# A change to a kernel

A Trainium2 kernel in raw Bass. Each change is traced through the code before it is run; then its result is given, and at the end why.

## The inputs

From the reference program:

~~~python
D_MODEL = 1024
BATCH = 1
SEQ = 1024
DEPTH = 2
DEC_BATCH = 1
DEC_SEQ = 32
PAST_LEN = 512
CHUNK = 64
HEAD_DIM = 64
MIX_WIDTH = D_MODEL
A_WIDTH = MIX_WIDTH // 2
N_HEADS_A = A_WIDTH // HEAD_DIM
N_KV_A = 2
GROUP_A = N_HEADS_A // N_KV_A
KV_WIDTH_A = N_KV_A * HEAD_DIM
WINDOW = 128
WINDOW_CHUNKS = WINDOW // CHUNK
SWA_CACHE = min(WINDOW, PAST_LEN)
ROPE_THETA = 10000.0
R_WIDTH = MIX_WIDTH - A_WIDTH
N_HEADS_R = R_WIDTH // HEAD_DIM
DECAY_LORA = max(32, int(round(1.8 * D_MODEL ** 0.5 / 32)) * 32)
AAA_LORA = max(32, int(round(1.8 * D_MODEL ** 0.5 / 32)) * 32)
GATE_LORA = max(32, int(round(0.6 * D_MODEL ** 0.8 / 32)) * 32)
RWKV_PROJ = 3 * R_WIDTH + DECAY_LORA + AAA_LORA + GATE_LORA
GN_EPS = 6.4e-4
IN_COLS = A_WIDTH + 2 * KV_WIDTH_A + RWKV_PROJ
MEM_LEN = 256
MEM_HEADS = 4
MEM_HEAD_DIM = 128
MEM_WIDTH = MEM_HEADS * MEM_HEAD_DIM
D_FF = -(-8 * D_MODEL // (3 * 256)) * 256
RMS_EPS = 1e-6
NEG_INF = -1e30
N_NORMS = 7
~~~

The reference program's inputs, by name, type and shape:

~~~text
x_prompt: float32 [1, 1024, 1024]
mem_prompt: float32 [1, 256, 1024]
x_sample: float32 [1, 32, 1024]
cache_swa_k: float32 [2, 1, 128, 2, 64]
cache_swa_v: float32 [2, 1, 128, 2, 64]
cache_mem_k: float32 [2, 1, 256, 4, 128]
cache_mem_v: float32 [2, 1, 256, 4, 128]
state_rwkv: float32 [2, 1, 8, 64, 64]
state_shift: float32 [2, 1, 1, 1824]
norm_gains: float32 [2, 7, 1024]
w_in: float32 [2, 1024, 2592]
attn_sink: float32 [2, 8]
shift_mu: float32 [2, 1824]
rwkv_vecs: float32 [2, 6, 512]
rwkv_rk: float32 [2, 8, 64]
rwkv_w2: float32 [2, 64, 512]
rwkv_a2: float32 [2, 64, 512]
rwkv_g2: float32 [2, 160, 512]
w_out: float32 [2, 1024, 1024]
w_mem_q: float32 [2, 1024, 512]
w_mem_kv: float32 [2, 1024, 1024]
w_mem_o: float32 [2, 512, 1024]
w_gate_up: float32 [2, 1024, 5632]
w_down: float32 [2, 2816, 1024]
~~~

## The kernel

This version passes the check below. Parts that the changes do not touch are left out, as marked.

~~~python
from contextlib import ExitStack
import numpy as np
import concourse.bass as bass
from concourse import mybir
F32 = mybir.dt.float32
F32R = mybir.dt.float32r
ALU = mybir.AluOpType
ACT = mybir.ActivationFunctionType
AX = mybir.AxisListType
P = 128
D_MODEL, SEQ, DEC_SEQ, DEPTH, PAST_LEN = 1024, 1024, 32, 2, 512
T = SEQ + DEC_SEQ
CH = 3
CW = T // CH
DB = D_MODEL // P
HEAD, CHUNK, WINDOW = 64, 64, 128
# ... lines 17 to 27 left out
TILES = SEQ // P
# ... lines 29 to 33 left out
C_ID, C_PERM, C_MEAN, C_BD, C_BDM, C_CEN = (i * P for i in range(6))
# ... lines 35 to 38 left out
C_AE = 16 * P
C_AO = C_AE + 4 * 256
C_EPS = C_AO + 256
C_COLS = C_EPS + 2
def constants():
# ... lines 44 to 61 left out
    for it in range(4):
        at = C_AE + it * 256
# ... lines 64 to 79 left out
def build(nc, io, ctx):
    def sb(name, shape, dt=F32):
        return ctx.enter_context(nc.sbuf_tensor(name, shape, dt))
    R1 = sb("R1", [P, DB, T])
    R2 = sb("R2", [P, DB, T])
    HH, HL = sb("HH", [P, DB, T], F32R), sb("HL", [P, DB, T], F32R)
    GH, GL = sb("GH", [P, 2, T], F32R), sb("GL", [P, 2, T], F32R)
    TMP = sb("TMP", [P, 3, T])
    WRAW = sb("WRAW", [P, 2, 1024])
    WH, WL = sb("WH", [P, 2, 1024], F32R), sb("WL", [P, 2, 1024], F32R)
    CST = sb("CST", [P, C_COLS])
# ... lines 91 to 93 left out
    ST = sb("ST", [P, 64])
    EC = sb("EC", [P, 40])
    AUX = sb("AUX", [P, 1088])
    PS = ctx.enter_context(nc.psum_tensor("PS", [P, 8 * 512], F32))
# ... lines 98 to 102 left out
    def S(name):
        if name.endswith("_psum"):
            name = "product_for_vector" if name in for_vector else "product_for_scalar"
        if name not in sems:
            sems[name] = ctx.enter_context(nc.semaphore(name))
        return sems[name]
    def give(e, *names):
        for name in names:
            e.sem_inc(S(name), 1)
    def bank(b, a=0, z=512):
# ... lines 113 to 123 left out
    def cst(at, w=P):
        return CST[:, at:at + w]
    ident, perm, mean = cst(C_ID), cst(C_PERM), cst(C_MEAN)
# ... lines 127 to 132 left out
    RT = r1tail[:, 0:768].rearrange("p (a t) -> p a t", t=P)
    SC = r2flat[:, 3 * T:3 * T + 2048].rearrange("p (h k) -> p h k", h=8)
    PT = tflat[:, 0:2048].rearrange("p (h k q) -> p h k q", h=8, k=2)
    RU = TMP[:, 2, 0:768].rearrange("p (a t) -> p a t", t=P)
    VST = TMP[:, 2, 768:896]
    KCR = TMP[:, 2, 896:1024]
    QR = R2[:, 5, 0:512].rearrange("p (a t) -> p a t", t=P)
    KR = R2[:, 5, 512:1024].rearrange("p (v s t) -> p v s t", v=2, s=2)
    VT = AUX[:, 0:256].rearrange("p (s t) -> p s t", s=2)
    OT = AUX[:, 256:768].rearrange("p (a t) -> p a t", t=P)
    KO = AUX[:, 768:896]
    COS, SIN = R2[:, 6, :], R2[:, 7, :]
# ... lines 145 to 174 left out
    HS = [0, 2, 4, 6, 1, 3, 5, 7]
    DOWN_BANKS = [6, 7, 0, 1, 2, 3, 4, 5]
    block = ctx.enter_context(nc.Block())
    def w_block(w, l, c0, cols=P, kb=DB):
        return w[bass.ds(l, 1)].rearrange("a (k p) n -> p (a k) n", p=P)[:, 0:kb, bass.ds(c0, cols)]
    @block.sync
    def _(e):
        def weight(slot, src, view=None):
# ... lines 183 to 188 left out
        def stream(w, l, pairs, c0=0):
# ... lines 190 to 192 left out
        with e.Fori(0, DEPTH) as l:
# ... lines 194 to 210 left out
            with e.Fori(0, PAIRS) as j:
# ... lines 212 to 214 left out
                e.sem_inc(S("w_free1"), -1)
                lw = WRAW[:, 1, :]
                parts = ((lw[0:64, 0:P], io["rwkv_w2"][bass.ds(l, 1)]), (lw[64:128, 0:P], io["rwkv_a2"][bass.ds(l, 1)]),
# ... lines 218 to 239 left out
    def _(e):
# ... lines 241 to 253 left out
            e.sem_inc(S("xin_free"), -1)
# ... lines 255 to 268 left out
        with e.Fori(0, DEPTH) as l:
# ... lines 270 to 298 left out
            move(COS, io["long"][0])
            move(SIN, io["long"][1])
            moved(2)
            give(e, "cos_ready")
            def store_att(n, c0):
                e.wait_ge(S("ot_ready"), 1)
                e.sem_inc(S("ot_ready"), -1)
# ... lines 306 to 313 stand in the diff
                move(lay(okey).rearrange("a b m h d -> (a b m) (h d)"), KO[0:n, :])
                move(lay(oval).rearrange("a b m h d -> (a b m) (h d)"), VT[0:n, slot, :])
                moved(2)
            store_kv(P, 1, "new_swa_k_prompt", "new_swa_v_prompt")
            for v in range(2):
                e.wait_ge(S("kcr_free"), 1)
                e.sem_inc(S("kcr_free"), -1)
                for g in range(2):
                    move(KCR[:, g * HEAD:(g + 1) * HEAD], lay("cache_swa_k").rearrange("a b m h d -> (a b m) h d")[:, v, :])
                moved(2)
                give(e, "kcr_ready")
            e.wait_ge(S("vt_free"), 1)
            e.sem_inc(S("vt_free"), -1)
# ... lines 327 to 332 stand in the diff
            def level_masks(u):
                _, n, tiles, levels = unit(u)
                mask = lambda at: CST[0:n, at:at + n].unsqueeze(1).broadcast_to([n, 2 * tiles, n])
# ... lines 336 to 338 left out
                for s in range(levels):
                    e.wait_ge(S("elt_free"), 1)
                    e.sem_inc(S("elt_free"), -1)
                    e.tensor_tensor(heads(ELF, (s % 2) * 512, n, tiles), lt, mask(C_LV + s * P), ALU.mult).then_inc(S("elt_ready"), 1)
                    if s == 0:
                        e.tensor_tensor(xt, lt, mask(C_NU), ALU.mult).then_inc(S("pool_done"), 1)
                        e.wait_ge(S("pool_done"), 1)
                        e.sem_inc(S("pool_done"), -1)
                        e.tensor_tensor(xt, xt, mask(C_ID), ALU.add).then_inc(S("xt_ready"), 1)
# ... lines 348 to 376 left out
            for g, out in ((0, "new_state_shift_prompt"), (1, "new_state_shift_sample")):
                o = lay(out).rearrange("a b c n -> (a b c) n")
                at = g * 64
# ... lines 380 to 409 left out
    def _(e):
        def claim(*banks):
            for b in banks:
                e.wait_ge(S(f"bank{b}"), 1)
                e.sem_inc(S(f"bank{b}"), -1)
        def transposes(items, b, name, base=0):
            claim(b)
            for n, (src, off) in enumerate(items):
                k, m = src.shape
                ins = e.matmul(PS[0:m, b * 512 + off:b * 512 + off + k], src, CST[0:k, C_ID:C_ID + k],
                               is_transpose=True, start=True, stop=True)
            ins.then_inc(S(name), 1)
# ... lines 422 to 428 left out
        def dense8(slot, b0, name, m=P, n=T, cw=CW, ch=CH):
# ... lines 430 to 482 left out
        with e.Fori(0, DEPTH) as l:
# ... lines 484 to 498 left out
            barrier(e, "pe")
            dense_pair()
            for n in range(8):
# ... lines 502 to 543 stand in the diff
                for v in range(2):
# ... lines 545 to 553 stand in the diff
                e.sem_inc(S("kcr_ready"), -1)
# ... lines 555 to 561 stand in the diff
                t0, n, tiles, _ = unit(u)
                for x in range(tiles):
                    transposes([(R1[:, a, t0 + x * n:t0 + (x + 1) * n], o * P) for o, a in enumerate((0, 2, 3, 4))], x, "tm_psum")
            def scores(u, x):
                t0, n, _, _ = unit(u)
                tok = slice(t0 + x * n, t0 + (x + 1) * n)
                for h in range(2):
                    p = slice(h * HEAD, (h + 1) * HEAD)
                    b = 2 + h - 2 * x
                    claim(b)
                    out = PS[0:n, b * 512:b * 512 + 4 * n].rearrange("p (a t) -> p a t", a=4)
                    e.matmul(out[:, 0:4:3, :], R1[p, 2, tok], R1[p, 0:2, tok], start=True, stop=True)
                    e.matmul(out[:, 1:3, :], R1[p, 3, tok], R1[p, 0:2, tok], start=True, stop=True).then_inc(S("sm_psum"), 1)
            def low(u):
                t0, n, tiles, _ = unit(u)
                for h in range(2):
                    p = slice(h * HEAD, (h + 1) * HEAD)
                    claim(2 + h)
                    for x in range(tiles):
                        tok = slice(t0 + x * n, t0 + (x + 1) * n)
                        at = (2 + h) * 512 + x * n
                        ins = e.matmul(PS[0:n, at:at + n], R1[p, 0, tok], R1[p, 2, tok], start=True, stop=True)
                    ins.then_inc(S("l_psum"), 1)
            def value_parts(u):
# ... lines 586 to 597 left out
                for x in range(tiles):
                    for h in range(2):
                        at = 1536 + x * P + h * HEAD
# ... lines 601 to 603 left out
            def level_left(u, s):
# ... lines 605 to 609 left out
                for x in range(tiles):
                    if s == 0:
                        claim(2 + x)
                    for h in range(2):
                        g, at = 2 * x + h, (2 + x) * 512 + h * n
# ... lines 615 to 637 left out
            def solved(u):
# ... lines 639 to 652 left out
                for x in range(tiles):
                    for h in range(2):
                        at = 1536 + x * P + h * HEAD
# ... lines 656 to 862 left out
    def _(e):
        def copy(dst, src):
            return e.copy(dst, src)
# ... lines 866 to 869 left out
        def evac(slot, dst, m=P, cw=CW, ch=CH, name="dense_psum", b0=None, then=True):
# ... lines 871 to 878 left out
                e.sem_inc(S("act_done"), -1)
# ... lines 880 to 882 left out
        def inverse_root(dst, b0, eps, n=T):
# ... lines 884 to 889 left out
                e.sem_inc(S("act_done"), -1)
                give(e, f"bank{b0 + c}")
            e.activation(dst[:, 0:n], dst[:, 0:n], ACT.Exp, scale=-0.5).then_inc(S("rms_ready"), 1)
        def square(src, s, n=T):
            e.wait_ge(S("sq_free"), 1)
            e.sem_inc(S("sq_free"), -1)
            e.activation(TMP[:, s, 0:n], src, ACT.Square).then_inc(S("sq_ready"), 1)
        def squares(src, n=T):
# ... lines 898 to 902 left out
        def block_squares():
            for b in range(DB):
                e.wait_ge(S("r1_ready"), 1)
                e.sem_inc(S("r1_ready"), -1)
                e.activation(R2[:, b, :], R1[:, b, :], ACT.Square).then_inc(S("r1sq_ready"), 1)
            root_means()
        def highs(src, n=T):
            for b in range(DB):
                e.wait_ge(S("ht_ready"), 1)
                e.sem_inc(S("ht_ready"), -1)
                copy(HH[:, b, 0:n], src(b)[:, 0:n]).then_inc(S("hh_ready"), 1)
# ... lines 914 to 919 left out
        def tokens_in(n, dst):
            e.wait_ge(S("xT_psum"), 1)
            e.sem_inc(S("xT_psum"), -1)
            ins = copy(dst, PS[:, 0:512].rearrange("p (b t) -> p b t", b=4)[:, :, 0:n])
            ins.then_inc(S("act_done"), 1)
            e.wait_ge(S("act_done"), 1)
            e.sem_inc(S("act_done"), -1)
            give(e, "bank0", "xin_act")
        give(e, "sq_free", "sq_free", "ot_free", "elt_free", "elt_free")
        with e.Fori(0, MEM // P) as j:
            tokens_in(P, R1[:, 0:4, bass.ds(j * P, P)])
        e.wait_ge(S("memT_saved_act"), 1)
        e.sem_inc(S("memT_saved_act"), -1)
        with e.Fori(0, TILES) as j:
            tokens_in(P, R1[:, 0:4, bass.ds(j * P, P)])
        tokens_in(DEC_SEQ, R1[:, 0:4, SEQ:T])
# ... lines 936 to 938 left out
        with e.Fori(0, DEPTH) as l:
            e.wait_ge(S("prm_psum"), 1)
            e.sem_inc(S("prm_psum"), -1)
            ins = copy(PRM[:, :], PS[:, 3584:3584 + PRM_ROWS])
            ins.then_inc(S("act_done"), 1)
            e.wait_ge(S("act_done"), 1)
            e.sem_inc(S("act_done"), -1)
            give(e, "bank7", "prm_ready")
# ... lines 947 to 960 left out
                e.sem_inc(S("act_done"), -1)
# ... lines 962 to 971 left out
            def raw(m=P):
                def dst(c):
                    if c < CH - 1:
                        return [(PRAW[0:m, 1 + c * CW:1 + (c + 1) * CW], 0, CW)]
                    w = SEQ - c * CW
                    return [(PRAW[0:m, 1 + c * CW:1 + SEQ], 0, w), (PRAW[0:m, SEQ + 2:T + 2], w, CW)]
                return dst
            for n, (s, m) in enumerate(((1, P), (0, P), (1, 32))):
                e.wait_ge(S("praw_free"), 1)
                e.sem_inc(S("praw_free"), -1)
# ... lines 982 to 987 left out
            e.sem_inc(S("act_done"), -1)
            e.activation(SG1, SG1, ACT.Sigmoid).then_inc(S("act_done"), 1)
            e.wait_ge(S("act_done"), 1)
            e.sem_inc(S("act_done"), -1)
# ... lines 992 to 1031 stand in the diff
                copy(KO[0:n, :], PS[0:n, 0:P]).then_inc(S("act_done"), 1)
# ... lines 1033 to 1041 stand in the diff
                e.wait_ge(S("kc_psum"), 1)
                e.sem_inc(S("kc_psum"), -1)
                copy(KR[:, v, 1, :], PS[:, v * 512:v * 512 + P]).then_inc(S("act_done"), 1)
                e.wait_ge(S("act_done"), 1)
                e.sem_inc(S("act_done"), -1)
                give(e, f"bank{v}")
# ... lines 1048 to 1054 stand in the diff
                _, n, tiles, _ = unit(u)
                for x in range(tiles):
                    e.wait_ge(S("tm_psum"), 1)
                    e.sem_inc(S("tm_psum"), -1)
                    copy(ATM[0:n, x, :], PS[0:n, x * 512:x * 512 + P])
                    copy(bkv(u)[0:n, x, :, :], PS[0:n, x * 512 + P:(x + 1) * 512].rearrange("p (a t) -> p a t", a=3)).then_inc(S("act_done"), 1)
                    e.wait_ge(S("act_done"), 1)
                    e.sem_inc(S("act_done"), -1)
# ... lines 1063 to 1066 left out
                copy(MVS[0:n, 0:tiles, :], PS[0:n, 1536:1536 + tiles * P].rearrange("p (x t) -> p x t", x=tiles)).then_inc(S("act_done"), 1)
                e.wait_ge(S("act_done"), 1)
                e.sem_inc(S("act_done"), -1)
                give(e, "bank3", "mv_ready")
            def levels_left(u):
                _, n, tiles, levels = unit(u)
                for s in range(levels):
                    for x in range(tiles):
# ... lines 1075 to 1079 left out
                        copy(T1F[0:n, w], PS[0:n, (2 + x) * 512:(2 + x) * 512 + 2 * n]).then_inc(S("t1_ready"), 1)
# ... lines 1081 to 1084 left out
                copy(PTS[:, 0:tiles, 0:n], PS[:, 1024:1024 + tiles * n].rearrange("p (x t) -> p x t", x=tiles)).then_inc(S("act_done"), 1)
                e.wait_ge(S("act_done"), 1)
                e.sem_inc(S("act_done"), -1)
# ... lines 1088 to 1090 left out
                copy(QS[0:n, 0:tiles, :], PS[0:n, 1536:1536 + tiles * P].rearrange("p (x t) -> p x t", x=tiles)).then_inc(S("act_done"), 1)
                e.wait_ge(S("act_done"), 1)
                e.sem_inc(S("act_done"), -1)
# ... lines 1094 to 1099 left out
                copy(YY[:, t0:t0 + tiles * n], PS[:, yb * 512:yb * 512 + tiles * n]).then_inc(S("act_done"), 1)
                e.wait_ge(S("act_done"), 1)
                e.sem_inc(S("act_done"), -1)
# ... lines 1103 to 1106 left out
                    e.sem_inc(S("praw_free"), -1)
# ... lines 1108 to 1116 left out
                    e.sem_inc(S("act_done"), -1)
# ... lines 1118 to 1123 left out
                    e.sem_inc(S("act_done"), -1)
# ... lines 1125 to 1130 left out
                    e.sem_inc(S("act_done"), -1)
# ... lines 1132 to 1141 left out
                e.sem_inc(S("act_done"), -1)
# ... lines 1143 to 1160 left out
                    e.sem_inc(S("act_done"), -1)
# ... lines 1162 to 1171 left out
                    e.sem_inc(S("act_done"), -1)
# ... lines 1173 to 1175 left out
                e.sem_inc(S("act_done"), -1)
# ... lines 1177 to 1184 left out
            e.sem_inc(S("act_done"), -1)
# ... lines 1186 to 1212 left out
                    e.sem_inc(S("act_done"), -1)
                    give(e, f"bank{6 + kt}")
                give(e, "ckt_ready")
            def cross(i, n):
# ... lines 1217 to 1219 left out
                for h in range(4):
                    ins = e.activation(CP[0:n, h, :], PS[0:n, h * MEM:(h + 1) * MEM], ACT.Exp, bias=ST[0:n, 4 + h:5 + h], scale=float(P) ** -0.5,
                                       accum_out=ST[0:n, 8 + h:9 + h])
                ins.then_inc(S("act_done"), 1)
                e.wait_ge(S("act_done"), 1)
                e.sem_inc(S("act_done"), -1)
# ... lines 1226 to 1231 left out
                    e.sem_inc(S("act_done"), -1)
# ... lines 1233 to 1261 left out
                        e.sem_inc(S("act_done"), -1)
# ... lines 1263 to 1295 left out
                e.sem_inc(S("act_done"), -1)
# ... lines 1297 to 1303 left out
    def _(e):
# ... lines 1305 to 1307 left out
            e.tensor_tensor(WL[:, slot, :], WRAW[:, slot, :], WH[:, slot, :].bitcast(F32), ALU.subtract).then_inc(S("dve_done"), 1)
            e.wait_ge(S("dve_done"), 1)
            e.sem_inc(S("dve_done"), -1)
# ... lines 1311 to 1318 left out
            e.tensor_tensor(TMP[:, 2, 0:n], TMP[:, 2, 0:n], TMP[:, s, 0:n], ALU.add).then_inc(S("dve_done"), 1)
            e.wait_ge(S("dve_done"), 1)
            e.sem_inc(S("dve_done"), -1)
# ... lines 1322 to 1325 left out
            e.sem_inc(S("dve_done"), -1)
# ... lines 1327 to 1331 left out
        def scaled(dst, src, gain, n=T):
# ... lines 1333 to 1335 left out
        def normed(src, which, t, n=T):
            g = G_AT + which * DB
            scaled(t(0)[:, 0:n], src[:, 0, 0:n], g, n).then_inc(S("ht_ready"), 1)
            for b in range(DB):
                if b < DB - 1:
                    scaled(t(b + 1)[:, 0:n], src[:, b + 1, 0:n], g + b + 1, n).then_inc(S("ht_ready"), 1)
                e.wait_ge(S("hh_ready"), 1)
                e.sem_inc(S("hh_ready"), -1)
                e.tensor_tensor(HL[:, b, 0:n], t(b)[:, 0:n], HH[:, b, 0:n].bitcast(F32), ALU.subtract).then_inc(S("dve_done"), 1)
                e.wait_ge(S("dve_done"), 1)
                e.sem_inc(S("dve_done"), -1)
                give(e, "h_ready")
        def add_normed(which, then=True):
            for b in range(DB):
                scaled(R2[:, b, :], R2[:, b, :], G_AT + which * DB + b).then_inc(S("dve_done"), 1)
                e.wait_ge(S("dve_done"), 1)
                e.sem_inc(S("dve_done"), -1)
                e.tensor_tensor(R1[:, b, :], R1[:, b, :], R2[:, b, :], ALU.add).then_inc(S("dve_done"), 1)
                e.wait_ge(S("dve_done"), 1)
                e.sem_inc(S("dve_done"), -1)
                if then:
                    give(e, "r1_ready")
        def add_and_norm(post, pre):
            add_normed(post)
            e.wait_ge(S("rms_ready"), 1)
            e.sem_inc(S("rms_ready"), -1)
# ... lines 1362 to 1368 stand in the diff
        def tokens_in(n, dst):
            e.wait_ge(S("xT_dve_psum"), 1)
            e.sem_inc(S("xT_dve_psum"), -1)
            e.tensor_copy(dst, PS[:, 512:1024].rearrange("p (b t) -> p b t", b=4)[:, :, 0:n]).then_inc(S("dve_done"), 1)
            e.wait_ge(S("dve_done"), 1)
            e.sem_inc(S("dve_done"), -1)
            give(e, "bank1")
            e.wait_ge(S("xin_act"), 1)
            e.sem_inc(S("xin_act"), -1)
            give(e, "xin_free")
        with e.Fori(0, MEM // P) as j:
            tokens_in(P, R1[:, 4:8, bass.ds(j * P, P)])
# ... lines 1381 to 1389 left out
        with e.Fori(0, DEPTH) as l:
            e.memset(TMP[:, 0, 0:P], 0.0).then_inc(S("dve_done"), 1)
            e.wait_ge(S("dve_done"), 1)
            e.sem_inc(S("dve_done"), -1)
# ... lines 1394 to 1409 left out
            def shifted(dst, mu, sh, m=P):
                e.memset(PRAW[0:m, 0:1], 0.0).then_inc(S("dve_done"), 1)
                e.wait_ge(S("dve_done"), 1)
                e.sem_inc(S("dve_done"), -1)
                e.tensor_copy(PRAW[0:m, SEQ + 1:SEQ + 2], sh).then_inc(S("dve_done"), 1)
                e.wait_ge(S("dve_done"), 1)
                e.sem_inc(S("dve_done"), -1)
                e.wait_ge(S("praw_ready"), 1)
                e.sem_inc(S("praw_ready"), -1)
                e.tensor_tensor(dst[:, 0:SEQ], PRAW[0:m, 0:SEQ], PRAW[0:m, 1:SEQ + 1], ALU.subtract).then_inc(S("dve_done"), 1)
                e.wait_ge(S("dve_done"), 1)
                e.sem_inc(S("dve_done"), -1)
                e.tensor_tensor(dst[:, SEQ:T], PRAW[0:m, SEQ + 1:T + 1], PRAW[0:m, SEQ + 2:T + 2], ALU.subtract).then_inc(S("dve_done"), 1)
                e.wait_ge(S("dve_done"), 1)
                e.sem_inc(S("dve_done"), -1)
                e.scalar_tensor_tensor(out=dst[:, 0:SEQ], in0=dst[:, 0:SEQ], scalar=mu, in1=PRAW[0:m, 1:SEQ + 1], op0=ALU.mult, op1=ALU.add).then_inc(S("dve_done"), 1)
                e.wait_ge(S("dve_done"), 1)
                e.sem_inc(S("dve_done"), -1)
                e.scalar_tensor_tensor(out=dst[:, SEQ:T], in0=dst[:, SEQ:T], scalar=mu, in1=PRAW[0:m, SEQ + 2:T + 2], op0=ALU.mult, op1=ALU.add).then_inc(S("dve_done"), 1)
                e.wait_ge(S("dve_done"), 1)
                e.sem_inc(S("dve_done"), -1)
            def kept(at, m=P):
                for g, col in ((0, SEQ), (16, T + 1)):
                    e.tensor_copy(at(g), PRAW[0:m, col:col + 1]).then_inc(S("dve_done"), 1)
                    e.wait_ge(S("dve_done"), 1)
                    e.sem_inc(S("dve_done"), -1)
                give(e, "praw_free")
            for b, (dst, m) in enumerate(((TWA, P), (SG1, P), (SG2[0:32, :], 32))):
# ... lines 1438 to 1444 left out
            e.memset(KR[:, :, 1, :], 0.0).then_inc(S("dve_done"), 1)
            e.wait_ge(S("dve_done"), 1)
            e.sem_inc(S("dve_done"), -1)
# ... lines 1448 to 1530 stand in the diff
                e.wait_ge(S("sm_psum"), 2)
                e.sem_inc(S("sm_psum"), -2)
                src = PS[0:n, 1024 * (1 - x):1024 * (2 - x)].rearrange("p (h c) -> p h c", h=2)
                dst = LTM[0:n, :].rearrange("p (a c) -> p a c", a=3)[:, :, 0:2 * tiles * n].rearrange("p a (g t) -> p g a t", t=n)
                m3 = CST[0:n, C_M3:C_M3 + 3 * P].rearrange("p (a t) -> p a t", a=3)[:, :, 0:n]
                e.tensor_tensor(dst[:, 2 * x:2 * x + 2, :, :], src[:, :, 0:3 * n].rearrange("p h (a t) -> p h a t", a=3),
                                m3.unsqueeze(1).broadcast_to([n, 2, 3, n]), ALU.mult)
                e.tensor_tensor(heads(tflat, 1536 + (u % 2) * 512, n, tiles)[:, 2 * x:2 * x + 2, :], src[:, :, 3 * n:4 * n],
                                     m3[:, 2, :].unsqueeze(1).broadcast_to([n, 2, n]), ALU.mult).then_inc(S("dve_done"), 1)
                e.wait_ge(S("dve_done"), 1)
                e.sem_inc(S("dve_done"), -1)
                give(e, f"bank{2 - 2 * x}", f"bank{3 - 2 * x}")
                if x == tiles - 1:
                    give(e, "lt_ready", "sm_ready")
            def low(u):
# ... lines 1546 to 1548 left out
                mask = lambda at: CST[0:n, at:at + n].unsqueeze(1).broadcast_to([n, 2 * tiles, n])
                src = PS[0:n, 1024:2048].rearrange("p (h c) -> p h c", h=2)[:, :, 0:tiles * n].rearrange("p h (x t) -> p x h t", x=tiles)
                dst = heads(XXF, 0, n, tiles)
                e.tensor_tensor(dst.rearrange("p (x h) t -> p x h t", h=2), src,
                                     mask(C_NL).rearrange("p (x h) t -> p x h t", h=2), ALU.mult).then_inc(S("dve_done"), 1)
                e.wait_ge(S("dve_done"), 1)
                e.sem_inc(S("dve_done"), -1)
# ... lines 1556 to 1576 left out
                e.tensor_scalar(STMP, SBD, EC[:, ec:ec + 1], None, ALU.mult).then_inc(S("dve_done"), 1)
                e.wait_ge(S("dve_done"), 1)
                e.sem_inc(S("dve_done"), -1)
# ... lines 1580 to 1592 left out
                e.tensor_copy(PC[:, 0:3], PRM[:, bass.ds(MU_AT + j, 9)][:, 0:9:4]).then_inc(S("dve_done"), 1)
                e.wait_ge(S("dve_done"), 1)
                e.sem_inc(S("dve_done"), -1)
                e.tensor_copy(PC[:, 3:9], PRM[:, bass.ds(RV_AT + j, 21)][:, 0:21:4]).then_inc(S("dve_done"), 1)
                e.wait_ge(S("dve_done"), 1)
                e.sem_inc(S("dve_done"), -1)
                e.tensor_copy(PC[:, 9:12], PRM[:, bass.ds(SH_AT + j, 9)][:, 0:9:4]).then_inc(S("dve_done"), 1)
                e.wait_ge(S("dve_done"), 1)
                e.sem_inc(S("dve_done"), -1)
                e.tensor_copy(PC[:, 12:13], PRM[:, bass.ds(RK_AT + j, 1)]).then_inc(S("dve_done"), 1)
                e.wait_ge(S("dve_done"), 1)
                e.sem_inc(S("dve_done"), -1)
                e.tensor_scalar(PC[:, 13:14], PC[:, 6:7], -1.0, 1.0, ALU.mult, ALU.add).then_inc(S("dve_done"), 1)
                e.wait_ge(S("dve_done"), 1)
                e.sem_inc(S("dve_done"), -1)
# ... lines 1608 to 1616 left out
                        e.tensor_copy(LW, WRAW[:, 1, 0:3 * P]).then_inc(S("dve_done"), 1)
                        e.wait_ge(S("dve_done"), 1)
                        e.sem_inc(S("dve_done"), -1)
# ... lines 1620 to 1624 left out
                e.sem_inc(S("dve_done"), -1)
                e.memset(SEG[:, 0:T:CHUNK], 0.0).then_inc(S("dve_done"), 1)
                e.wait_ge(S("dve_done"), 1)
                e.sem_inc(S("dve_done"), -1)
# ... lines 1629 to 1631 left out
                e.tensor_tensor_scan(DD, SEG, DD2, 0.0, ALU.mult, ALU.add).then_inc(S("dve_done"), 1)
                e.wait_ge(S("dve_done"), 1)
                e.sem_inc(S("dve_done"), -1)
                d = DD[:, 0:SEQ].rearrange("p (c t) -> p c t", t=CHUNK)
                e.tensor_copy(ST[:, 0:16], d[:, :, 31]).then_inc(S("dve_done"), 1)
                e.wait_ge(S("dve_done"), 1)
                e.sem_inc(S("dve_done"), -1)
                e.tensor_copy(ST[:, 16:17], DD[:, SEQ + 15:SEQ + 16]).then_inc(S("dve_done"), 1)
                e.wait_ge(S("dve_done"), 1)
                e.sem_inc(S("dve_done"), -1)
                e.tensor_tensor(EC[:, 0:16], d[:, :, 63], ST[:, 0:16], ALU.subtract).then_inc(S("dve_done"), 1)
# ... lines 1643 to 1891 left out
def kernel(**inputs):
# ... lines 1893 to 1897 left out
    for name, a in [(n, inputs[n]) for n in INPUTS] + [("consts", c), ("long", long)]:
        arrays[f"in_{name}"] = np.ascontiguousarray(a)
        io[name] = nc.dram_tensor(f"in_{name}", arrays[f"in_{name}"].shape, F32, kind="ExternalInput").ap()
    for name, shape in OUTPUTS:
        io[name] = nc.dram_tensor(f"out_{name}", shape, F32, kind="ExternalOutput").ap()
# ... lines 1903 to 1905 left out
~~~

## The check

Each version is built for the chip and then run in the instruction-level simulator with its race detector on. The run must end, and the outputs must be finite and agree with the reference within bounds. A version can fail by a data race, a semaphore race, a deadlock, NaN or inf, wrong values, a read of memory that it has not written, or a refusal by the build. The simulator fills memory that was never written with NaN and refuses most reads of bytes that still belong to an earlier tile.

## Change 1, to the kernel above

~~~diff
--- before.py
+++ after.py
@@ -306,8 +306,16 @@
                 move(mix_dram[:, 0:4, bass.ds(c0, n)], OT[:, :, 0:n])
                 moved()
                 give(e, "ot_free")
-            with e.Fori(0, TILES) as i:
+            def rotary(n, c0):
+                tok = bass.ds(c0, n)
+                e.wait_ge(S("rt_free"), 1)
+                e.sem_inc(S("rt_free"), -1)
+                e.tensor_tensor(RT[:, :, 0:n], R1[:, 0:6, tok], COS[:, tok].unsqueeze(1).broadcast_to([P, 6, n]), ALU.mult).then_inc(S("rt_ready"), 1)
+            rotary(P, 0)
+            with e.Fori(0, TILES - 1) as i:
+                rotary(P, i * P + P)
                 store_att(P, i * P)
+            store_att(P, SEQ - P)
             def store_kv(n, slot, okey, oval):
                 e.wait_ge(S("ko_ready"), 1)
                 e.sem_inc(S("ko_ready"), -1)
@@ -327,6 +335,7 @@
             move(VT[:, 1, :], lay("cache_swa_v").rearrange("a b m h d -> (a b m) (h d)"))
             moved()
             give(e, "vcache_ready")
+            rotary(DEC_SEQ, SEQ)
             store_att(DEC_SEQ, SEQ)
             store_kv(DEC_SEQ, 0, "new_swa_k_sample", "new_swa_v_sample")
             barrier(e, "pool")
@@ -502,42 +511,41 @@
                 dense8(n % 2, 3 * (n % 2), "dense_psum")
             e.wait_ge(S("cos_pe"), 1)
             e.sem_inc(S("cos_pe"), -1)
-            def att(i, n, slot, parts):
+            def swapped(i, n):
                 tok = bass.ds(i, n)
-                claim(0, 1)
-                e.matmul(PS[:, 0:4 * n].rearrange("p (a t) -> p a t", a=4), perm, R1[:, 0:4, tok], start=True, stop=True)
-                e.matmul(PS[:, 512:512 + 2 * n].rearrange("p (a t) -> p a t", a=2), perm, R1[:, 4:6, tok], start=True, stop=True).then_inc(S("swap_psum"), 1)
+                claim(5, 6)
+                e.matmul(PS[:, 2560:2560 + 4 * n].rearrange("p (a t) -> p a t", a=4), perm, R1[:, 0:4, tok], start=True, stop=True)
+                e.matmul(PS[:, 3072:3072 + 2 * n].rearrange("p (a t) -> p a t", a=2), perm, R1[:, 4:6, tok], start=True, stop=True).then_inc(S("swap_psum"), 1)
+            def scores(g, n, parts):
+                if g == 0:
+                    e.wait_ge(S("qk_ready"), 1)
+                    e.sem_inc(S("qk_ready"), -1)
+                p = slice(g * HEAD, (g + 1) * HEAD)
+                for q in range(4):
+                    if q % 2 == 0:
+                        claim(2 + q // 2)
+                    for ks, nk, col in parts:
+                        keys = KR[p, q // 2, :, :].rearrange("p s t -> p (s t)") if len(parts) == 1 else KR[p, q // 2, ks, 0:nk]
+                        ins = e.matmul(PS[0:n, 1024 + q * 256 + col:1024 + q * 256 + col + nk], QR[p, q, 0:n], keys, start=True, stop=True)
+                ins.then_inc(S("score_psum"), 1)
+            def values(n):
                 e.wait_ge(S("vst_ready"), 1)
                 e.sem_inc(S("vst_ready"), -1)
-                transposes([(VST[:, 0:n], 0)], 6, "v_psum")
-                e.wait_ge(S("qk_ready"), 1)
-                e.sem_inc(S("qk_ready"), -1)
-                for hs, h in enumerate(HS):
-                    p = (h % 2) * HEAD
-                    if hs % 2 == 0:
-                        claim(2 + hs // 2)
-                    for ks, nk, col in parts:
-                        at = 1024 + hs * 256 + col
-                        ins = e.matmul(PS[0:n, at:at + nk], QR[p:p + HEAD, h // 2, 0:n], KR[p:p + HEAD, h // 4, ks, 0:nk] if not (len(parts) == 1)
-                                       else KR[p:p + HEAD, h // 4, :, :].rearrange("p s t -> p (s t)"), start=True, stop=True)
-                    if hs % 2 == 1:
-                        ins.then_inc(S("score_psum"), 1)
+                transposes([(VST[:, 0:n], 0)], 7, "v_psum")
+            def weighted(g, n, parts):
                 e.wait_ge(S("prob_ready"), 1)
                 e.sem_inc(S("prob_ready"), -1)
                 kparts = [(0, 0, P), (1, P, P)] if len(parts) == 1 else [(ks, col, nk) for ks, nk, col in parts]
-                for g in range(4):
-                    b = (0, 1, 6, 7)[g]
-                    transposes([(SC[0:n, 2 * g + hh, col:col + nk], hh * 256 + kt * P) for hh in range(2)
+                for b in range(2):
+                    transposes([(SC[0:n, 4 * g + 2 * b + hh, col:col + nk], hh * 256 + kt * P) for hh in range(2)
                                 for kt, (ks, col, nk) in enumerate(kparts)], b, "pT_psum")
                 e.wait_ge(S("pT_ready"), 1)
                 e.sem_inc(S("pT_ready"), -1)
-                claim(2)
-                for hs, h in enumerate(HS):
-                    p, kv = (h % 2) * HEAD, h // 4
+                claim(4)
+                for q in range(4):
                     for kt, (ks, col, nk) in enumerate(kparts):
-                        ins = e.matmul(PS[p:p + HEAD, 1024 + (h // 2) * n:1024 + (h // 2) * n + n],
-                                       VT[0:nk, ks, kv * HEAD:(kv + 1) * HEAD], PT[0:nk, hs, kt, 0:n],
-                                       start=(kt == 0), stop=(kt == 1))
+                        ins = e.matmul(PS[g * HEAD:(g + 1) * HEAD, 2048 + q * n:2048 + (q + 1) * n], VT[0:nk, ks, (q // 2) * HEAD:(q // 2 + 1) * HEAD],
+                                       PT[0:nk, 4 * g + q, kt, 0:n], start=(kt == 0), stop=(kt == 1))
                 ins.then_inc(S("o_psum"), 1)
             def keys_out(n, slot):
                 claim(0)
@@ -545,9 +553,24 @@
                     ins = e.matmul(PS[0:n, v * HEAD:(v + 1) * HEAD], KR[0:HEAD, v, slot, 0:n], CST[0:HEAD, C_ID:C_ID + HEAD],
                                    is_transpose=True, start=True, stop=True)
                 ins.then_inc(S("ko_psum"), 1)
-            with e.Fori(0, TILES // 2) as i:
-                for s in range(2):
-                    att((i * 2 + s) * P, P, s, [(0, 256, 0)])
+            both = [(0, 256, 0)]
+            def tile(i, last):
+                if not last:
+                    swapped(i, P)
+                    scores(0, P, both)
+                weighted(0, P, both)
+                if not last:
+                    scores(1, P, both)
+                weighted(1, P, both)
+                if not last:
+                    values(P)
+            swapped(0, P)
+            scores(0, P, both)
+            scores(1, P, both)
+            values(P)
+            with e.Fori(0, TILES - 1) as i:
+                tile(i * P + P, False)
+            tile(None, True)
             keys_out(P, 1)
             for v in range(2):
                 e.wait_ge(S("kcr_ready"), 1)
@@ -555,7 +578,12 @@
                 transposes([(KCR[:, :], 0)], v, "kc_psum")
             e.wait_ge(S("vcache_ready"), 1)
             e.sem_inc(S("vcache_ready"), -1)
-            att(SEQ, DEC_SEQ, 0, [(0, DEC_SEQ, 0), (1, P, DEC_SEQ)])
+            cached = [(0, DEC_SEQ, 0), (1, P, DEC_SEQ)]
+            swapped(SEQ, DEC_SEQ)
+            values(DEC_SEQ)
+            for g in range(2):
+                scores(g, DEC_SEQ, cached)
+                weighted(g, DEC_SEQ, cached)
             keys_out(DEC_SEQ, 0)
             barrier(e, "pe")
             def by_token(u):
@@ -992,40 +1020,49 @@
             e.activation(SG2[0:32, :], SG2[0:32, :], ACT.Sigmoid).then_inc(S("act_done"), 1)
             e.wait_ge(S("act_done"), 1)
             e.sem_inc(S("act_done"), -1)
-            def att(i, n, slot, width, kts):
+            def exps(g, n, width):
+                at = g * 20
+                e.wait_ge(S("nm_ready"), 1)
+                e.sem_inc(S("nm_ready"), -1)
+                for q in range(4):
+                    h = 4 * g + q
+                    e.activation(SC[0:n, h, 0:width], SC[0:n, h, 0:width], ACT.Exp, bias=ST[0:n, at + 4 + q:at + 5 + q], scale=1.0,
+                                 accum_out=ST[0:n, at + 8 + q:at + 9 + q])
+                e.activation(ST[0:n, at + 12:at + 16], ST[0:n, at + 12:at + 16], ACT.Exp).then_inc(S("exp_ready"), 1)
+            def value_stage(i, n):
                 copy(VST[:, 0:n], R1[:, 6, bass.ds(i, n)]).then_inc(S("vst_ready"), 1)
+            def values(n, slot):
                 e.wait_ge(S("v_psum"), 1)
                 e.sem_inc(S("v_psum"), -1)
-                copy(VT[0:n, slot, :], PS[0:n, 3072:3072 + P]).then_inc(S("act_done"), 1)
+                copy(VT[0:n, slot, :], PS[0:n, 3584:3584 + P]).then_inc(S("act_done"), 1)
                 e.wait_ge(S("act_done"), 1)
                 e.sem_inc(S("act_done"), -1)
-                give(e, "bank6")
-                e.wait_ge(S("nm_ready"), 1)
-                e.sem_inc(S("nm_ready"), -1)
-                for hs in range(8):
-                    ins = e.activation(SC[0:n, hs, 0:width], SC[0:n, hs, 0:width], ACT.Exp, bias=ST[0:n, 16 + hs:17 + hs], scale=1.0,
-                                       accum_out=ST[0:n, 24 + hs:25 + hs])
-                e.activation(ST[0:n, 32:40], ST[0:n, 32:40], ACT.Exp).then_inc(S("exp_ready"), 1)
-                for g in range(4):
-                    b = (0, 1, 6, 7)[g]
+                give(e, "bank7")
+            def weighted(g, n, kts):
+                for b in range(2):
                     e.wait_ge(S("pT_psum"), 1)
                     e.sem_inc(S("pT_psum"), -1)
                     for kt, nk in enumerate(kts):
                         src = bank(b).rearrange("p (h k q) -> p h k q", h=2, k=2)
-                        ins = copy(PT[0:nk, 2 * g:2 * g + 2, kt, 0:n], src[0:nk, :, kt, 0:n])
+                        at = 4 * g + 2 * b
+                        ins = copy(PT[0:nk, at:at + 2, kt, 0:n], src[0:nk, :, kt, 0:n])
                     ins.then_inc(S("act_done"), 1)
                     e.wait_ge(S("act_done"), 1)
                     e.sem_inc(S("act_done"), -1)
                     give(e, f"bank{b}")
                 give(e, "pT_ready")
-                e.wait_ge(S("ot_free"), 1)
-                e.sem_inc(S("ot_free"), -1)
+                if g == 0:
+                    e.wait_ge(S("ot_free"), 1)
+                    e.sem_inc(S("ot_free"), -1)
                 e.wait_ge(S("o_psum"), 1)
                 e.sem_inc(S("o_psum"), -1)
-                copy(OT[:, :, 0:n], PS[:, 1024:1024 + 4 * n].rearrange("p (a t) -> p a t", a=4)).then_inc(S("act_done"), 1)
+                p = slice(g * HEAD, (g + 1) * HEAD)
+                copy(OT[p, :, 0:n], PS[p, 2048:2048 + 4 * n].rearrange("p (a t) -> p a t", a=4)).then_inc(S("act_done"), 1)
                 e.wait_ge(S("act_done"), 1)
                 e.sem_inc(S("act_done"), -1)
-                give(e, "bank2", "ot_ready")
+                give(e, "bank4")
+                if g == 1:
+                    give(e, "ot_ready")
             def keys_out(n):
                 e.wait_ge(S("ko_psum"), 1)
                 e.sem_inc(S("ko_psum"), -1)
@@ -1033,9 +1070,24 @@
                 e.wait_ge(S("act_done"), 1)
                 e.sem_inc(S("act_done"), -1)
                 give(e, "bank0", "ko_ready")
-            with e.Fori(0, TILES // 2) as i:
-                for s in range(2):
-                    att((i * 2 + s) * P, P, s, 256, (P, P))
+            def tile(i, slot, last):
+                if not last:
+                    value_stage(i, P)
+                exps(1, P, 256)
+                weighted(0, P, (P, P))
+                if not last:
+                    exps(0, P, 256)
+                weighted(1, P, (P, P))
+                if not last:
+                    values(P, slot)
+            value_stage(0, P)
+            exps(0, P, 256)
+            values(P, 0)
+            with e.Fori(0, TILES // 2 - 1) as i:
+                tile((i * 2 + 1) * P, 1, False)
+                tile((i * 2 + 2) * P, 0, False)
+            tile(SEQ - P, 1, False)
+            tile(None, None, True)
             keys_out(P)
             give(e, "vt_free", "kcr_free")
             for v in range(2):
@@ -1048,7 +1100,11 @@
                 if v == 0:
                     give(e, "kcr_free")
             give(e, "kc_ready")
-            att(SEQ, DEC_SEQ, 0, DEC_SEQ + P, (DEC_SEQ, P))
+            value_stage(SEQ, DEC_SEQ)
+            values(DEC_SEQ, 0)
+            for g in range(2):
+                exps(g, DEC_SEQ, DEC_SEQ + P)
+                weighted(g, DEC_SEQ, (DEC_SEQ, P))
             keys_out(DEC_SEQ)
             barrier(e, "act")
             def by_token(u):
@@ -1362,7 +1418,7 @@
             normed(R1, pre, in_r2)
         e.wait_ge(S("cst_dve"), 1)
         e.sem_inc(S("cst_dve"), -1)
-        give(e, "xin_free", "w_free0", "w_free1", "praw_free")
+        give(e, "xin_free", "w_free0", "w_free1", "praw_free", "rt_free")
         e.memset(SHC, 0.0).then_inc(S("dve_done"), 1)
         e.wait_ge(S("dve_done"), 1)
         e.sem_inc(S("dve_done"), -1)
@@ -1448,83 +1504,94 @@
             e.memset(VT[:, 1, :], 0.0).then_inc(S("dve_done"), 1)
             e.wait_ge(S("dve_done"), 1)
             e.sem_inc(S("dve_done"), -1)
-            def att(i, n, slot, width, mask):
-                tok = bass.ds(i, n)
-                cs, sn = (x[:, tok].unsqueeze(1).broadcast_to([P, 6, n]) for x in (COS, SIN))
-                e.tensor_tensor(RT[:, :, 0:n], R1[:, 0:6, tok], cs, ALU.mult).then_inc(S("dve_done"), 1)
-                e.wait_ge(S("dve_done"), 1)
-                e.sem_inc(S("dve_done"), -1)
+            def rotary(i, n, slot):
+                sn = SIN[:, bass.ds(i, n)].unsqueeze(1).broadcast_to([P, 4, n])
                 e.wait_ge(S("swap_psum"), 1)
                 e.sem_inc(S("swap_psum"), -1)
-                e.tensor_tensor(RU[:, 0:4, 0:n], PS[:, 0:4 * n].rearrange("p (a t) -> p a t", a=4), sn[:, 0:4, :], ALU.mult).then_inc(S("dve_done"), 1)
-                e.wait_ge(S("dve_done"), 1)
-                e.sem_inc(S("dve_done"), -1)
-                e.tensor_tensor(RU[:, 4:6, 0:n], PS[:, 512:512 + 2 * n].rearrange("p (a t) -> p a t", a=2), sn[:, 0:2, :], ALU.mult).then_inc(S("dve_done"), 1)
-                e.wait_ge(S("dve_done"), 1)
-                e.sem_inc(S("dve_done"), -1)
-                give(e, "bank0", "bank1")
-                e.tensor_tensor(QR[:, :, 0:n], RT[:, 0:4, 0:n], RU[:, 0:4, 0:n], ALU.add).then_inc(S("dve_done"), 1)
-                e.wait_ge(S("dve_done"), 1)
-                e.sem_inc(S("dve_done"), -1)
+                e.tensor_tensor(RU[:, 0:4, 0:n], PS[:, 2560:2560 + 4 * n].rearrange("p (a t) -> p a t", a=4), sn, ALU.mult)
+                e.tensor_tensor(RU[:, 4:6, 0:n], PS[:, 3072:3072 + 2 * n].rearrange("p (a t) -> p a t", a=2), sn[:, 0:2, :], ALU.mult).then_inc(S("dve_done"), 1)
+                e.wait_ge(S("dve_done"), 1)
+                e.sem_inc(S("dve_done"), -1)
+                give(e, "bank5", "bank6")
+                e.wait_ge(S("rt_ready"), 1)
+                e.sem_inc(S("rt_ready"), -1)
+                e.tensor_tensor(QR[:, :, 0:n], RT[:, 0:4, 0:n], RU[:, 0:4, 0:n], ALU.add)
                 e.tensor_tensor(KR[:, :, slot, 0:n], RT[:, 4:6, 0:n], RU[:, 4:6, 0:n], ALU.add).then_inc(S("dve_done"), 1)
                 e.wait_ge(S("dve_done"), 1)
                 e.sem_inc(S("dve_done"), -1)
+                give(e, "rt_free", "qk_ready")
+            def masked(g, n, width, mask):
+                at = g * 20
+                e.wait_ge(S("score_psum"), 1)
+                e.sem_inc(S("score_psum"), -1)
+                src = PS[0:n, 1024:2048].rearrange("p (h k) -> p h k", h=4)[:, :, 0:width]
+                dst = SC[0:n, 4 * g:4 * g + 4, 0:width]
                 if mask is None:
-                    e.wait_ge(S("kc_ready"), 1)
-                    e.sem_inc(S("kc_ready"), -1)
-                give(e, "qk_ready")
-                s = SC[0:n, :, 0:width]
-                for g in range(4):
-                    e.wait_ge(S("score_psum"), 1)
-                    e.sem_inc(S("score_psum"), -1)
-                    src = PS[0:n, 1024 + g * 512:1536 + g * 512].rearrange("p (h k) -> p h k", h=2)[:, :, 0:width]
-                    dst = SC[0:n, 2 * g:2 * g + 2, 0:width]
-                    if mask is None:
-                        e.tensor_scalar(dst, src, HEAD ** -0.5, None, ALU.mult).then_inc(S("dve_done"), 1)
-                        e.wait_ge(S("dve_done"), 1)
-                        e.sem_inc(S("dve_done"), -1)
-                        give(e, f"bank{2 + g}")
-                    else:
-                        e.scalar_tensor_tensor(out=dst, in0=src, scalar=HEAD ** -0.5, in1=mask.unsqueeze(1).broadcast_to([n, 2, width]),
-                                                    op0=ALU.mult, op1=ALU.add).then_inc(S("dve_done"), 1)
-                        e.wait_ge(S("dve_done"), 1)
-                        e.sem_inc(S("dve_done"), -1)
-                        give(e, f"bank{2 + g}")
-                e.tensor_reduce(ST[0:n, 0:8], s, AX.X, ALU.max).then_inc(S("dve_done"), 1)
-                e.wait_ge(S("dve_done"), 1)
-                e.sem_inc(S("dve_done"), -1)
-                e.tensor_tensor(ST[0:n, 8:16], ST[0:n, 0:8], ST[0:n, 40:48], ALU.max).then_inc(S("dve_done"), 1)
-                e.wait_ge(S("dve_done"), 1)
-                e.sem_inc(S("dve_done"), -1)
-                e.tensor_scalar(ST[0:n, 16:24], ST[0:n, 8:16], -1.0, None, ALU.mult).then_inc(S("dve_done"), 1)
-                e.wait_ge(S("dve_done"), 1)
-                e.sem_inc(S("dve_done"), -1)
-                e.tensor_tensor(ST[0:n, 32:40], ST[0:n, 40:48], ST[0:n, 8:16], ALU.subtract).then_inc(S("dve_done"), 1)
+                    e.tensor_scalar(dst, src, HEAD ** -0.5, None, ALU.mult).then_inc(S("dve_done"), 1)
+                    e.wait_ge(S("dve_done"), 1)
+                    e.sem_inc(S("dve_done"), -1)
+                    give(e, "bank2", "bank3")
+                else:
+                    e.scalar_tensor_tensor(out=dst, in0=src, scalar=HEAD ** -0.5, in1=mask.unsqueeze(1).broadcast_to([n, 4, width]),
+                                                op0=ALU.mult, op1=ALU.add).then_inc(S("dve_done"), 1)
+                    e.wait_ge(S("dve_done"), 1)
+                    e.sem_inc(S("dve_done"), -1)
+                    give(e, "bank2", "bank3")
+                e.tensor_reduce(ST[0:n, at:at + 4], dst, AX.X, ALU.max).then_inc(S("dve_done"), 1)
+                e.wait_ge(S("dve_done"), 1)
+                e.sem_inc(S("dve_done"), -1)
+                e.scalar_tensor_tensor(out=ST[0:n, at + 4:at + 8], in0=ST[0:n, at:at + 4], scalar=-1.0, in1=ST[0:n, 48 + 4 * g:52 + 4 * g],
+                                            op0=ALU.mult, op1=ALU.min).then_inc(S("dve_done"), 1)
+                e.wait_ge(S("dve_done"), 1)
+                e.sem_inc(S("dve_done"), -1)
+                e.tensor_tensor(ST[0:n, at + 12:at + 16], ST[0:n, 40 + 4 * g:44 + 4 * g], ST[0:n, at + 4:at + 8], ALU.add).then_inc(S("dve_done"), 1)
                 e.wait_ge(S("dve_done"), 1)
                 e.sem_inc(S("dve_done"), -1)
                 give(e, "nm_ready")
+            def normalised(g, n, width):
+                at = g * 20
+                s = SC[0:n, 4 * g:4 * g + 4, 0:width]
                 e.wait_ge(S("exp_ready"), 1)
                 e.sem_inc(S("exp_ready"), -1)
-                e.tensor_tensor(ST[0:n, 0:8], ST[0:n, 24:32], ST[0:n, 32:40], ALU.add).then_inc(S("dve_done"), 1)
-                e.wait_ge(S("dve_done"), 1)
-                e.sem_inc(S("dve_done"), -1)
-                e.reciprocal(ST[0:n, 0:8], ST[0:n, 0:8]).then_inc(S("dve_done"), 1)
-                e.wait_ge(S("dve_done"), 1)
-                e.sem_inc(S("dve_done"), -1)
-                e.tensor_tensor(s, s, ST[0:n, 0:8].unsqueeze(2).broadcast_to([n, 8, width]), ALU.mult).then_inc(S("dve_done"), 1)
-                e.wait_ge(S("dve_done"), 1)
-                e.sem_inc(S("dve_done"), -1)
-                give(e, "prob_ready")
+                e.tensor_tensor(ST[0:n, at + 16:at + 20], ST[0:n, at + 8:at + 12], ST[0:n, at + 12:at + 16], ALU.add).then_inc(S("dve_done"), 1)
+                e.wait_ge(S("dve_done"), 1)
+                e.sem_inc(S("dve_done"), -1)
+                e.reciprocal(ST[0:n, at + 16:at + 20], ST[0:n, at + 16:at + 20]).then_inc(S("dve_done"), 1)
+                e.wait_ge(S("dve_done"), 1)
+                e.sem_inc(S("dve_done"), -1)
+                e.tensor_tensor(s, s, ST[0:n, at + 16:at + 20].unsqueeze(2).broadcast_to([n, 4, width]), ALU.mult).then_inc(S("prob_ready"), 1)
             e.tensor_copy(ST[:, 40:44], SINK[:, 0:8:2]).then_inc(S("dve_done"), 1)
             e.wait_ge(S("dve_done"), 1)
             e.sem_inc(S("dve_done"), -1)
             e.tensor_copy(ST[:, 44:48], SINK[:, 1:8:2]).then_inc(S("dve_done"), 1)
             e.wait_ge(S("dve_done"), 1)
             e.sem_inc(S("dve_done"), -1)
-            with e.Fori(0, TILES // 2) as i:
-                att((i * 2) * P, P, 0, 256, CST[:, bass.ds(C_AE + i * 256, 256)])
-                att((i * 2 + 1) * P, P, 1, 256, CST[:, C_AO:C_AO + 256])
-            att(SEQ, DEC_SEQ, 0, DEC_SEQ + P, None)
+            e.tensor_scalar(ST[:, 48:56], ST[:, 40:48], -1.0, None, ALU.mult).then_inc(S("dve_done"), 1)
+            e.wait_ge(S("dve_done"), 1)
+            e.sem_inc(S("dve_done"), -1)
+            def tile(mask, i, slot, next_mask, last):
+                masked(1, P, 256, mask)
+                if not last:
+                    rotary(i, P, slot)
+                normalised(0, P, 256)
+                if not last:
+                    masked(0, P, 256, next_mask)
+                normalised(1, P, 256)
+            even = lambda i: CST[:, bass.ds(C_AE + i * 256, 256)]
+            odd = CST[:, C_AO:C_AO + 256]
+            rotary(0, P, 0)
+            masked(0, P, 256, even(0))
+            with e.Fori(0, TILES // 2 - 1) as i:
+                tile(even(i), (i * 2 + 1) * P, 1, odd, False)
+                tile(odd, (i * 2 + 2) * P, 0, even(i + 1), False)
+            tile(even(TILES // 2 - 1), SEQ - P, 1, odd, False)
+            tile(odd, None, None, None, True)
+            e.wait_ge(S("kc_ready"), 1)
+            e.sem_inc(S("kc_ready"), -1)
+            rotary(SEQ, DEC_SEQ, 0)
+            for g in range(2):
+                masked(g, DEC_SEQ, DEC_SEQ + P, None)
+                normalised(g, DEC_SEQ, DEC_SEQ + P)
             barrier(e, "dve")
             def scores(u, x):
                 _, n, tiles, _ = unit(u)
~~~

### Trace

1. Hunks in order.
 - Pool: new `rotary` writes RT from R1[0:6] and COS, with semaphores rt_free and rt_ready. It runs once ahead, then i = 0..6 of `rotary(i*P+P)` and `store_att(i*P)`, then a last store.
 - Pool: `rotary(DEC_SEQ, SEQ)` before the sample store.
 - PE: `att` is split into swapped (banks 5, 6), scores (banks 2, 3, four heads), values (bank 7) and weighted (banks 0, 1, then 4).
 - PE: seven software-pipelined tiles plus a last one; then the sample part.
 - Scalar: exps, value_stage, values and weighted per half g; ST at 20g; OT by partition half.
 - Scalar: pipelined loop and sample part.
 - Vector: initial rt_free.
 - Vector: rotary, masked and normalised per half; SC heads 4g..4g+3; ST[48:56] holds negated sinks.

2. Head mapping. HS was [0,2,4,6,1,3,5,7]. For g = 0 the heads are 0,2,4,6, with old p = 0, h//2 = q and h//4 = q//2. New code uses `QR[p, q, 0:n]` and `KR[p, q // 2, ...]` with p = g*64. The two agree, and so do V columns and output columns `2048 + q * n`. Layout is unchanged.

3. ST columns. g = 0 uses 0:20 and g = 1 uses 20:40; sinks are in 40:48 and negated sinks in 48:56, inside 64. The minimum of -max and -sink equals -max(max, sink), and `40 + ...` plus that gives sink - m. For g = 1, at+4 = 24:28, at+8 = 28:32, at+12 = 32:36, at+16 = 36:40. Nothing overlaps.

4. TMP bytes. T = 1056, so TMP[:,2] starts at flat element 2112, past PT's 2048. SC spans 3168..5215 of R2 and QR starts at 5280. SC's only sharers in this phase are its own users on Vector, Scalar and PE.

5. Banks. swapped claims 5, 6 and Vector gives `"bank5", "bank6"`. scores claims 2 (q=0) and 3 (q=2), and masked gives both. values claims and returns 7. Transposes claim 0, 1, which Scalar's weighted returns; `claim(4)` is matched by `give(e, "bank4")`. Counts balance. Scores of g = 0 and g = 1 come from different row tiles into the same banks, but the claim between them waits for Vector's read. In bank 4, each q's kt = 0 with start clears bits only after the previous q is complete, so accumulation is right.

6. RT handover. Could Pool overwrite RT of tile t? `rotary` on Pool waits rt_free, which Vector gives only after its wait on the KR add, with the QR add before it in the queue. Per layer 9 takes and 9 gives leave the initial 1. Pool's operands are all SBUF, so they are legal.

7. First Pool rotary of a layer: it reads R1[:, 0:6], evacuated by Scalar. Printed waits before it are only those of the COS load and rt_free. Pool lines 270 to 298, where an ordering with the evacuation could stand, are left out. This stays open and is not counted as established.

8. QR and KR. Vector's rotary for tile 1 overwrites QR, which scores(1) of tile 0 read. masked(1, tile 0) has already waited score_psum from that group, and matmuls complete in program order, so every reader is finished.

9. VT. values(tile 1) on PE is issued after weighted(1, tile 0). Its v_psum reaches Scalar after those matmuls finish, so slot 1 is written after its readers. The zeroed slot 1 read in tile 0 is ordered by prob_ready, since the memset was waited on.

10. SC, first trip. Queues:
 - Vector: rotary(0), masked(0,t0); then in the loop masked(1,t0), rotary(t1), normalised(0,t0), masked(0,t1), normalised(1,t0).
 - PE: swapped(t0), scores(0,t0), scores(1,t0), values(t0); then swapped(t1), scores(0,t1), weighted(0,t0), scores(1,t1), weighted(1,t0), values(t1).
 
 Question: what holds masked(0,t1) from writing SC heads 0..3 before weighted(0,t0) has transposed them?

11. The reader is `transposes([(SC[0:n, 4 * g + 2 * b + hh, col:col + nk], ...` with g = 0: heads 0..3 of SC. It starts on `e.wait_ge(S("prob_ready"), 1)`, met by the multiply in normalised(0,t0). The writer is masked's `dst = SC[0:n, 4 * g:4 * g + 4, 0:width]`, g = 0, the next Vector instruction after that multiply. Its only cross-engine wait is `e.wait_ge(S("score_psum"), 1)`. That increment comes from scores(0,t1), which PE issues before weighted(0,t0). It says nothing about the transposes.

12. Could another chain close it? scores(0,t1) needs banks 2, 3 from masked(1,t0) and qk_ready from rotary(t1), both before normalised(0,t0), so score_psum can already be 1 when the multiply ends. No pT_psum, pT_ready or bank0/bank1 is waited by Vector. nm_ready and exp_ready gate later work: masked(0,t1) contains no exp_ready wait, and the exp_ready taken by normalised(0,t0) came from exps(0,t0), before any transpose. No ordering exists. The same pair recurs on all seven loop trips.

13. Same-engine side: the multiply increments prob_ready and has no dve_done wait before masked(0,t1) writes the same SC bytes. PE's read is unprotected regardless. Vector's write may replace probabilities with the next tile's raw scores while PE transposes.

14. The g = 1 half for contrast: masked(1,t1) waits for scores(1,t1), issued after weighted(0,t0) but before weighted(1,t0). So SC heads 4..7 have the same gap: normalised(1,t0) is followed by masked(1,t1), and weighted(1,t0) comes after scores(1,t1) on PE. Both halves are exposed.

15. PT and OT. Scalar rewrites PT heads 0..3 only after taking o_psum of earlier halves; OT waits ot_free at g = 0 and ot_ready is given once at g = 1. Closed by those waits.

16. Progress. scores(0,t1) needs only Vector's masked(1,t0) and rotary(t1); rotary(t1) needs Pool's rotary(t1), issued before store_att(t0). weighted(0,t0) needs prob_ready; Scalar's exps(1,t0) needs nm_ready from masked(1,t0). No cycle appears. In the sample part kc_ready is given before value_stage, and Vector reaches rotary after it.

17. Weighing: the SC write by Vector against PE's transpose reads is unordered in the first loop trip, whatever the left-out lines hold. The Pool read of R1 is a possible additional race of the same class. Wrong values could follow, but the race detector should report first: a data race is forecast.

Verdict before the run: it fails with a data race (chance of passing: 4 in 100).

### Result

The version failed with a data race.

~~~text
RaceCondition: Single-core race (core 0)
WRITE(R2) without proper synchronization with prior op READ(R2) which is PE instruction #1041, but this WRITE is only synchronized with PE instructions through #1038.
Prior Instruction I-2086 :  PE Matmult out=[dt.float32@PS_set+256:[[4096, 128], [1, 128]]] in=[dt.float32@CST_set:[[3330, 128], [1, 128]], dt.float32@R2_set+3424:[[8448, 128], [1, 128]]] start_tensor_calc=True stop_tensor_calc=True is_transpose=True tile_size=(128, 128) tile_position=(0, 0) 
Current Instruction I-8917 : DVE TensorScalarPtr out=[dt.float32@R2_set+3168:[[8448, 128], [1, 1024]]] in=[dt.float32@PS_set+1024:[[4096, 128], [1, 1024]], 0.125, dt.float32@CST_set+3072:[[3330, 128], [0, 4], [1, 256]]] op0=AluOpType.mult reverse0=False op1=AluOpType.add reverse1=False apply_transpose=False is_tensor_scalar_addr=False is_scalar_tensor_tensor=True is_tensor_tensor_scan=False negate_second_output=False  update:S[dve_done]++1
~~~

## Trying a fix

Step 11 names this fault, step 14 its twin. PE #1041 is a head-1 transpose in `weighted(0, ...)` (3424 = 3168 + 256); DVE's R2+3168 write is `masked(0, ...)`. `tile` on PE must issue each `weighted` before the same half's `scores`, so that `score_psum` covers the transposes.

~~~diff
--- before.py
+++ after.py
@@ -558,10 +558,10 @@
                 if not last:
                     swapped(i, P)
-                    scores(0, P, both)
                 weighted(0, P, both)
                 if not last:
-                    scores(1, P, both)
+                    scores(0, P, both)
                 weighted(1, P, both)
                 if not last:
+                    scores(1, P, both)
                     values(P)
             swapped(0, P)
~~~

Each `score_psum` that `masked` takes now follows the old tile's transposes of that half in PE order, and no semaphore count changes. A cycle is the new risk: `weighted(0, ...)` needs `normalised(0, ...)`, which follows `rotary` and so needs `swapped`, still issued first; `weighted(1, ...)` needs `masked(0, ...)`, fed by the `scores` just before it. Neither closes a cycle. A later race at left-out lines, such as Pool's first RT write in layer 1, remains possible. Chance of passing: 84 in 100.

The patched version passed the check.

The run confirms that the new order in PE's `tile` holds under the race detector and ends; the patched version was not run on a chip. Both halves moved together, so the half-1 move is not proven alone. The patch cures the fault. It gives up issuing the next tile's `scores` ahead of the old half's value matmuls, though only the transposes had to come first; splitting `weighted` after its transposes would keep that.

## Why change 1 failed

The deciding rule, from the Trainium skill's architecture page, is that engines run independently and unsynchronised access to the same memory is a real hazard. In the kernel before the change, PE's `att` issued the next tile's scores after the old tile's transposes. Matmuls complete in program order, so Vector's wait on `score_psum` covered them. A chip could transpose raw scores (not run).

The trace in hindsight. The forecast was right. Steps 10 to 12 decided it, and the message reports the pair that they name. Step 14's second gap, on SC heads 4 to 7, is real in the printed order but was not reported; the patched version closes it with the same reordering. Step 7 rested on left-out lines. No line of the patch touches that Pool read, and the patched version raises no race in the simulator. Step 16's finding of no cycle was not tested to the end by the failing run; the patched version, with its own order on PE, runs to the end.

To carry over. When software pipelining moves a tile's producer matmuls ahead of the previous tile's reads on one engine, check each single-buffered operand: some wait before its overwrite must be one that is met only after those reads have completed, directly or through a chain of waits on other engines.
